# A change to a kernel

A Trainium2 kernel in raw Bass. Each change is traced through the code before it is run; then its result is given, and at the end why.

## The inputs

From the reference program:

~~~python
D_MODEL = 1024
BATCH = 1
SEQ = 256
DEPTH = 1
DEC_BATCH = 8
DEC_SEQ = 4
PAST_LEN = 2048
PAGE_SIZE = 128
ML_H = 4
ML_DK = 128
ML_DV = 128
ML_W = ML_H * ML_DV
MLSTM_CHUNK = 64
GD_H = 4
GD_DK = 128
GD_DV = 128
GD_W = GD_H * GD_DV
GD_CONV_CH = 2 * GD_H * GD_DK + GD_W
CONV_W = 4
GDN_CHUNK = 64
XA_H = 4
XA_DH = 128
XA_W = XA_H * XA_DH
MEM_LEN = 256
N_GROUPS = 4
EXPERTS_PER_GROUP = 4
N_EXPERTS = N_GROUPS * EXPERTS_PER_GROUP
TOP_K_IN_GROUP = 2
D_EXPERT = 512
EPS = 1e-6
IN_SIZES = (ML_H * ML_DK, ML_H * ML_DK, ML_W, ML_H, ML_H, ML_W,
            GD_CONV_CH, GD_H, GD_H, GD_W,
            XA_W,
            D_MODEL, D_MODEL, D_MODEL)
N_IN = sum(IN_SIZES)
kernel_name = 'hybrid_mlstm_gdn_memxattn_hmoe_step'
~~~

The reference program's inputs, by name, type and shape:

~~~text
x_prompt: float32 [1, 256, 1024]
x_sample: float32 [8, 4, 1024]
mem_prompt: float32 [1, 256, 1024]
cache_mem_k: float32 [1, 8, 256, 4, 128]
cache_mem_v: float32 [1, 8, 256, 4, 128]
state_mlstm_C: float32 [1, 8, 4, 128, 128]
state_mlstm_n: float32 [1, 8, 4, 128]
state_mlstm_m: float32 [1, 8, 4]
state_gdn_S: float32 [1, 8, 4, 128, 128]
state_gdn_conv: float32 [1, 8, 3, 1536]
norm_mix: float32 [1, 1024]
w_in: float32 [1, 1024, 7696]
b_igate: float32 [1, 4]
b_fgate: float32 [1, 4]
mlstm_norm: float32 [1, 512]
conv_w: float32 [1, 4, 1536]
a_log: float32 [1, 4]
dt_bias: float32 [1, 4]
gdn_norm: float32 [1, 128]
mem_norm: float32 [1, 1024]
w_mem_kv: float32 [1, 1024, 1024]
w_br_mlstm: float32 [1, 512, 1024]
w_br_gdn: float32 [1, 512, 1024]
w_br_xattn: float32 [1, 512, 1024]
w_out: float32 [1, 1024, 1024]
norm_ffn: float32 [1, 1024]
w_router_group: float32 [1, 1024, 4]
b_router_group: float32 [1, 4]
w_router_expert: float32 [1, 1024, 16]
b_router_expert: float32 [1, 16]
w_exp_gate: float32 [1, 16, 1024, 512]
w_exp_up: float32 [1, 16, 1024, 512]
w_exp_down: float32 [1, 16, 512, 1024]
final_norm: float32 [1024]
~~~

## The kernel

This version passes the check below. Parts that the changes do not touch are left out, as marked.

~~~python
from contextlib import ExitStack
import numpy as np
import concourse.bass as bass
from concourse import mybir
F32 = mybir.dt.float32
I32 = mybir.dt.int32
ALU = mybir.AluOpType
ACT = mybir.ActivationFunctionType
AX = mybir.AxisListType
D = 1024
KD = D // 128
SEQ, NB, DS = 256, 8, 4
NS = NB * DS
T = SEQ + NS
TILES = [(0, 128), (128, 128), (SEQ, NS)]
H, DH = 4, 128
W = H * DH
DA = DH + 1
L = 128
NP = SEQ // L
NCH = NP + NB
SUB = 64
CW = 4
CCH = 3 * W
NCT = CCH // 128
HIST = CW - 1
MEM = 256
G, EG = 4, 4
E = G * EG
SLOTS = 64
EPS = 1e-6
NEG = -1e30
RING, UNIT = 6, 4096
RING0 = 4
ATTN_SLOT = 3
NSCRAP = 40
ARENA, SMALL = 19056, 1515
QSCALE = DH ** -0.5
PASSES = -(-T // SLOTS)
LEVELS = 6
O_Q, O_K, O_V = 0, W, 2 * W
O_IF = 3 * W
O_MO = O_IF + 2 * H
O_GQKV = O_MO + W
O_GAB = O_GQKV + CCH
O_GOUT = O_GAB + 2 * H
O_XQ = O_GOUT + W
O_GATE = O_XQ + W
C_ID, C_NEGP, C_NEGS, C_LVL = 0, 128, 256, 288
C_SEL = C_LVL + LEVELS * 128
C_BROW = C_SEL + H * 128
C_BCOL = C_BROW + NB * NS
C_IOTA = C_BCOL + NB
C_TRI = C_IOTA + SLOTS
C_FIRST = C_TRI + 128
C_TID = C_FIRST + 3 * EG
# ... lines 57 to 63 stand in the diff
    t = np.zeros((128, C_ALL), np.float32)
    s, l = np.arange(128)[:, None], np.arange(128)[None, :]
    t[:, C_ID:C_ID + 128] = s == l
    t[:, C_NEGP:C_NEGP + 128] = np.where((s // L == l // L) & (s <= l), 0, NEG)
    t[:NS, C_NEGS:C_NEGS + NS] = np.where((s // DS == l // DS) & (s <= l), 0, NEG)[:NS, :NS]
    for k in range(LEVELS):
        n = 1 << k
        t[:, C_LVL + 128 * k:C_LVL + 128 * (k + 1)] = (s // n + 1 == l // n) & (l // n % 2 == 1)
    for h in range(H):
        t[h, C_SEL + 128 * h:C_SEL + 128 * (h + 1)] = 1
    for b in range(NB):
        t[:, C_BROW + NS * b:C_BROW + NS * (b + 1)] = np.arange(NS) // DS == b
        t[:, C_BCOL + b] = np.arange(128) % NS // DS == b
    t[:, C_IOTA:C_IOTA + SLOTS] = np.arange(SLOTS)
    t[:, C_TRI:C_TRI + 128] = s < l
# ... lines 79 to 84 stand in the diff
    return ap.to_broadcast(list(shape))
def build(nc, a, out):
    ctx = ExitStack()
    def sb(name, *shape):
        return ctx.enter_context(nc.sbuf_tensor(name, list(shape), F32))
    def sem(name):
        return ctx.enter_context(nc.semaphore(name))
    ring = sb("ring", 128, RING, UNIT)
    cst = sb("cst", 128, C_N)
    ones = sb("ones", 128, 128)
    hT = sb("hT", 128, KD, T)
    brT = [sb(f"brT{j}", 128, H, T) for j in range(3)]
    small = sb("small", 128, SMALL)
    arena = sb("arena", 128, ARENA)
    flag = ctx.enter_context(nc.sbuf_tensor("flag", [1, 1], I32))
    PS = ctx.enter_context(nc.psum_tensor("PS", [128, 8, 512], F32))
    ident = cst[:, C_ID:C_ID + 128]
    at = [0]
    def tiny(*shape):
        n = int(np.prod(shape[1:]))
        v = small[0:shape[0], at[0]:at[0] + n]
        at[0] += n
        assert at[0] <= SMALL
        if len(shape) == 3:
            v = v.rearrange("p (a b) -> p a b", b=shape[2])
        if len(shape) == 4:
            v = v.rearrange("p (a b c) -> p a b c", b=shape[2], c=shape[3])
        return v
    def place(start, *shape):
        n = int(np.prod(shape[1:]))
        assert start + n <= ARENA, (start, shape)
        v = arena[0:shape[0], start:start + n]
        if len(shape) == 3:
            v = v.rearrange("p (a b) -> p a b", b=shape[2])
        if len(shape) == 4:
            v = v.rearrange("p (a b c) -> p a b c", b=shape[2], c=shape[3])
        return v, start + n
    NV = 3 * KD + H + 1 + NB * H
    vecT = tiny(128, NV)
    tailT = tiny(128, NCT, HIST * (NB + 1))
    V_MIX, V_ML, V_GD, V_FFN = 0, KD, KD + H, KD + H + 1
    V_N0 = V_FFN + KD
    V_MEM = V_N0 + NB * H
    cwT = tiny(128, NCT, NB * HIST + CW)
    ss = tiny(128, 5)
    rstd = tiny(128, 5)
    gffn = tiny(128, KD)
    bias4 = tiny(H, 5)
    brb = tiny(128, 20)
# ... lines 134 to 142 left out
    COL_RS, COL_W, COL_IW, COL_EN, COL_G, COL_B, COL_EG, COL_KD = range(8)
    full = [sem(f"full{b}") for b in range(8)]
    free = [sem(f"free{b}") for b in range(8)]
    ring_full = [sem(f"ring_full{s}") for s in range(RING + 2)]
    uses, count = {}, [0] * 8
    def filled(name):
        b, n = uses[name]
        return full[b], n + 1
    def bank_of(name):
        return PS[:, uses[name][0], :]
    def freed(name):
        return free[uses[name][0]]
    dve_step, act_step = sem("dve_step"), sem("act_step")
    steps = {"dve": 0, "act": 0}
    def dstep(ins):
        steps["dve"] += 1
        ins.then_inc(dve_step, 1)
        nc.vector.wait_ge(dve_step, steps["dve"])
    def astep(ins):
        steps["act"] += 1
        ins.then_inc(act_step, 1)
        nc.scalar.wait_ge(act_step, steps["act"])
    S = {}
    def sg(name):
        if name not in S:
            S[name] = sem(name)
        return S[name]
    def taken(name):
        b, n = uses[name]
        return free[b], n + 1
    def lv(t, k):
        return LEVELS * t + k
    def spare(start, *shape):
        n = int(np.prod(shape[1:]))
        assert start + n <= (RING - RING0) * UNIT
        v = ring[0:shape[0], RING0:RING, :].rearrange("p a b -> p (a b)")[:, start:start + n]
        if len(shape) == 3:
            v = v.rearrange("p (a b) -> p a b", b=shape[2])
        if len(shape) == 4:
            v = v.rearrange("p (a b c) -> p a b c", b=shape[2], c=shape[3])
        return v, start + n
    KT, p = place(0, 128, H, MEM)
    memv, p = place(p, 128, 2, W)
    A0 = p
    xin, p = place(5828, 128, 5, D)
    memT, p = place(p, 128, KD, MEM)
    junk, p = place(p, 128, D)
    wg, p = place(p, 128, KD, 16)
    vrow, p = place(p, NV - KD, 128)
# ... lines 192 to 197 stand in the diff
    q_t, p = place(p, 128, 3, W)
    k_t, p = place(p, 128, 3, W)
    v_a, p = place(p, 128, 3, H * DA)
    mo, p = place(p, 128, 3, W)
    gout, p = place(p, 128, 3, W)
    M0 = p
    qTt, p = place(p, 128, W)
    kTt, p = place(p, 128, W)
    qwTt, p = place(p, 128, W)
    dT, p = place(p, 128, W)
    sT, p = place(p, 128, W)
    num, p = place(p, 128, W)
    Cp, p = place(p, 128, H, DA)
    k_stack, q = place(p, 128, DH)
    v_stack, _ = place(q, 128, DA)
    vblk, _ = place(M0, 128, NB, DA)
    sform, p = place(p + NB * DA + NB * NS, 128, 5, H * NS)
    rowG, _ = place(M0 + 5120, H, T)
    nrow, _ = place(M0 + 5408, NB * H + H, 128)
    gtmp, _ = place(M0 + 4608, 128, W)
    rset, _ = place(p - 640, H, T)
    early = [place(x, 128, 2, W)[0] for x in (B0, B0 + 3 * W, B0 + 6 * W, B0 + 6 * W + 3 * H * DA)]
    cvT, p = spare(0, 128, NCT, T)
    stmp, _ = spare(p, 128, 2, 4 * T)
    kT, p = spare(p, 128, W)
    qT, p = spare(p, 128, W)
    qdT, p = spare(p, 128, W)
    kbT, p = spare(p, 128, W)
    QKT, p = spare(p, 128, W)
    S0_ = p
    Cs, _ = spare((RING - RING0) * UNIT - H * NB * DA, 128, H, NB, DA)
    qwm, _ = place(M0 + NB * DA, 128, H, NB, NS)
    mixed, p = place(B0, 128, KD, T)
    sig, _ = place(p, 128, 2, T)
    B1 = p + 2 * W
    late_sig, p = place(B1 + H * NB * NS, 128, 6, T)
    assert p <= M0 - 3 * W
    mixT, _ = place(M0, 128, KD, T)
    def attn(start, *shape):
        n = int(np.prod(shape[1:]))
        assert start + n <= UNIT
        v = ring[0:shape[0], ATTN_SLOT, start:start + n]
        return (v.rearrange("p (a b) -> p a b", b=shape[2]) if len(shape) == 3 else v), start + n
    KTb, Vb = [None, None], [None] * 4
    KTb[0], p = attn(0, 128, H, MEM)
    KTb[1], p = attn(p, 128, H, MEM)
    spT, _ = attn(0, 128, 2, NB * 4 * NS)
    hcs, _ = attn(p, 128, 128)
    qm, p = attn(p, 128, H, NB * NS)
# ... lines 247 to 278 left out
    x2, p = place(ARENA - 3 * D, 128, 3, D)
# ... lines 280 to 283 left out
    xrows = nc.dram_tensor("moe_in", (2 * T, D), F32, kind="Internal").ap()
    zrows = nc.dram_tensor("moe_out", (2 * T, D), F32, kind="Internal").ap()
    slot_token = nc.dram_tensor("moe_token", (E * SLOTS, 1), mybir.dt.uint32, kind="Internal").ap()
    hT_flat = hT[:, :, :].rearrange("p a b -> p (a b)")
    PAIR_STEP = B1
    h2p, p = place(B0, 128, 3, D)
    assert p <= PAIR_STEP
    x2T = hT[:, :, :]
    hg, p = place(M0, 128, KD, 4 * SLOTS)
    assert PAIR_STEP + UNIT <= M0 and p <= ARENA - 3 * D
    xg0, p = place(UNIT, 128, D)
    assert p <= B0
    xg = [xg0, hT_flat[:, 0:D]]
    turned_w = [place(UNIT + D + T * j, 128, T)[0] for j in range(2)]
    assert UNIT + D + 2 * T <= B0
    tails = [brT[0][0:HIST * (NB + 1)].rearrange("p a b -> p (a b)")[:, 512 * g:512 * g + 512] for g in range(2)]
    tails.append(place(UNIT + D, HIST * (NB + 1), 512)[0])
    last_w = [hT_flat[:, 2 * D:2 * D + EG * SLOTS], place(B0 + 3 * D, 128, EG * SLOTS)[0],
              place(PAIR_STEP + UNIT, NS, EG * SLOTS)[0]]
    assert B0 + 3 * D + EG * SLOTS <= PAIR_STEP and PAIR_STEP + UNIT + EG * SLOTS <= M0
    yrows = ring[:, 2:4, :].rearrange("p a b -> p (a b)")[:, 0:3 * D].rearrange("p (t n) -> p t n", t=3)
    scaled = [xg[0][:, 0:512], xg[0][:, 512:1024], xg[1][:, 0:512]]
    gfin = cst[:, C_LVL + 512:C_LVL + 512 + D]
    assert C_LVL + 512 + D <= C_BCOL
    outp = [hT_flat[:, D:2 * D], brT[2][:, :, :].rearrange("p a b -> p (a b)")[:, 0:D]]
# ... lines 309 to 362 left out
    for kind, j, n in (("br", 0, 0), ("gate", 0, 0), ("gate", 0, 1), ("gate", 2, 0), ("br", 2, 0), ("gate", 2, 1),
# ... lines 364 to 367 left out
        else:
            units.append((("gate", j, n), cols_of(w_in, O_GATE + j * D + n * 512)))
# ... lines 370 to 382 left out
    GROUP = [("xT", j, (5, 6, 7, 5)[j]) for j in range(4)] + [("gu", e, e % 2) for e in range(4)]
# ... lines 384 to 422 left out
        before = UNIT_SLOT.count(s_)
# ... lines 424 to 491 left out
    def _(pe):
        def use(name, b):
            uses[name] = (b, count[b])
            if count[b]:
                pe.wait_ge(free[b], count[b])
            count[b] += 1
            return PS[:, b, :]
        def turn_rows(j, banks):
            n = NS if j == 2 else 128
            for hf, b in enumerate(banks):
                o = use(("xT", j, hf), b)
# ... lines 503 to 507 left out
        def run_ones(n):
            for _ in range(n):
                pe.matmul(PS[:, 5, 0:128], ones[:, :], ones[:, :], start=True, stop=True)
        pe.wait_ge(sg("ones"), 1)
        run_ones(9)
        pe.wait_ge(sg("id_in"), 16)
        pe.wait_ge(sg("xin3"), 16)
        turn_rows(3, (0, 1))
        pe.wait_ge(sg("mem_norm_in"), 16)
        o = use("memvec", 7)
        pe.transpose(o[:, 0:KD], memrow, ident[0:KD, 0:KD]).then_inc(full[7], 1)
        run_ones(2)
        pe.wait_ge(sg("xin4"), 16)
        turn_rows(4, (2, 3))
        pe.wait_ge(sg("vrow_in"), 16 * 5)
        o = use("vec", 6)
        pe.transpose(o[:, 0:NV - KD], vrow, ident[0:NV - KD, 0:NV - KD]).then_inc(full[6], 1)
        def samples(o, src, chunks, w, done):
            for k in range(chunks):
                for c in range(4):
                    ins = pe.matmul(o[NS * c:NS * c + NS, 0:128], src[:, k, SEQ:T], w(k)[:, 128 * c:128 * c + 128],
                                    start=(k == 0), stop=(k == chunks - 1))
            ins.then_inc(done, 1)
        def project(name, src, tiles, banks):
            pe.wait_ge(*unit_ready(name))
            for t, b in zip(tiles, banks):
                t0, n = TILES[t]
                o = use((name, t), b)
                if t == 2:
                    samples(o, src, KD, lambda k: unit(name)[:, 512 * k:512 * k + 512], full[b])
                    continue
                for k in range(KD):
                    ins = pe.matmul(o[0:n, :], src[:, k, t0:t0 + n], unit(name)[:, 512 * k:512 * k + 512],
                                    start=(k == 0), stop=(k == KD - 1))
                ins.then_inc(full[b], 1)
            unit_last[name] = (name, tiles[-1])
        oo = [use(("kvK", t), t) for t in range(2)]
        for half in range(2):
            for t in range(2):
                pe.wait_ge(*taken(("xT", 3 + t, half)))
                for k in range(4 * half, 4 * half + 4):
                    if t == 0 and k % 2 == 0:
                        pe.wait_ge(*(unit_ready("kvK") if k == 6 else (sg(f"kvK{k // 2}"), 16)))
                    ins = pe.matmul(oo[t], memT[:, k, 128 * t:128 * t + 128], unit("kvK")[:, 512 * k:512 * k + 512],
                                    start=(k == 0), stop=(k == KD - 1))
                if half:
                    ins.then_inc(full[t], 1)
        unit_last["kvK"] = ("kvK", 1)
        for j, banks in ((0, (4, 5)), (1, (7, 6)), (2, (4, 5))):
# ... lines 557 to 562 stand in the diff
            for h in range(2):
                for m in range(2):
                    ins = pe.transpose(o[:, 256 * h + 128 * m:256 * h + 128 * m + 128],
                                       memk[:, m, 128 * (2 * hf + h):128 * (2 * hf + h) + 128], ident)
            ins.then_inc(full[4 + hf], 1)
        pe.wait_ge(sg("crow_in"), 32)
        o = use("crow", 7)
        nr = NB * HIST + CW
# ... lines 571 to 584 stand in the diff
        pe.wait_ge(sg("rows"), 1)
        for j, (name, b) in enumerate((("cols", 7), ("dec", 6))):
            o = use(name, b)
            for t, (t0, n) in enumerate(TILES):
                ins = pe.transpose(o[0:n, 128 * t:128 * t + 128], STK[j][:, t0:t0 + n], ident)
            if j == 0:
                ins.then_inc(full[b], 1)
        pe.wait_ge(sg("ones"), 1)
        pe.wait_ge(sg("blk"), 1)
        pe.matmul(PS[:, 6, 384:384 + 2 * H * NCH], ones[64:64 + H, :], blk.rearrange("p j h c -> p (j h c)"),
                  start=True, stop=True).then_inc(full[6], 1)
        def in_chunks(t):
            n, m = TILES[t][1], min(L, TILES[t][1])
            return [(h, slice(c, c + m), slice(h * n + c, h * n + c + m)) for h in range(H) for c in range(0, n, m)]
        def in_blocks(t):
            n, m = TILES[t][1], min(SUB, TILES[t][1])
            return [(h, slice(c, c + m), slice(h * n + c, h * n + c + m)) for h in range(H) for c in range(0, n, m)]
        def spread_rows(name, b, row, t):
            t0, n = TILES[t]
            m = min(L, n)
            o = use(name, b)
            for h, r, hc in in_chunks(t):
                ins = pe.matmul(o[r, hc], cst[0:H, C_SEL + 128 * h:C_SEL + 128 * h + m],
                                row[:, t0 + r.start:t0 + r.stop], start=True, stop=True)
            ins.then_inc(full[b], 1)
        def turn(name, b, src, n):
            o = use(name, b)
            for h in range(H):
                ins = pe.transpose(o[:, h * n:(h + 1) * n], src[:, 128 * h:128 * h + 128], ident[0:n, 0:n])
            ins.then_inc(full[b], 1)
        def fill(k, halves=(0, 1)):
            b = 6 + k % 2
            u, c = f"g{k // 4}", k % 4
            if c == 0 and 0 in halves:
                pe.wait_ge(*unit_ready(u))
            if 0 in halves:
                use(("cv", k), b)
            o = bank_of(("cv", k))
            for kk in range(4 * halves[0], 4 * halves[-1] + 4):
                ins = pe.matmul(o[:, 0:T], unit(u)[:, 512 * kk + 128 * c:512 * kk + 128 * c + 128],
                                hT[:, kk, :], start=(kk == 0), stop=(kk == KD - 1))
            if 1 in halves:
                ins.then_inc(full[b], 1)
                unit_last[u] = ("cv", k)
        def fill_at(t, point):
            for k in FILL[t][point]:
                fill(k)
        def first_forms(t):
            n = TILES[t][1]
# ... lines 634 to 638 left out
        def query(h):
# ... lines 640 to 643 left out
            for kk in range(KD):
                ins = pe.matmul(o[:, 0:T], unit("xq")[:, 512 * kk + 128 * h:512 * kk + 128 * h + 128],
                                hT[:, kk, :], start=(kk == 0), stop=(kk == KD - 1))
# ... lines 647 to 702 left out
        for t, (t0, n) in enumerate(TILES):
# ... lines 704 to 722 left out
            for h, r, hc in in_chunks(t) if t < 2 else ():
                ins = pe.matmul(oo[h // 2][r, (h % 2) * DA:(h % 2 + 1) * DA], sx[r, hc],
                                v_a[r, t, h * DA:(h + 1) * DA], start=(h % 2 == 0), stop=(t == 0 and h % 2 == 1),
                                skip_group_check=True)
# ... lines 727 to 731 left out
            if t < 2:
                if t:
                    pe.wait_ge(*taken(("Cu", t - 1, 0)))
                    pe.wait_ge(*taken(("Cu", t - 1, 1)))
                    for h in range(H):
                        ins = pe.matmul(oo[h // 2][0:n, (h % 2) * DA:(h % 2 + 1) * DA], qwx[:, h * n:(h + 1) * n],
                                        Cp[:, h, :], start=False, stop=(h % 2 == 1), skip_group_check=True)
# ... lines 739 to 741 left out
                for h in range(H):
                    ins = pe.matmul(uu[h // 2][:, (h % 2) * DA:(h % 2 + 1) * DA],
                                    k_t[0:n, t, 128 * h:128 * h + 128], v_a[0:n, t, h * DA:(h + 1) * DA],
                                    start=(h % 2 == 0), stop=(h % 2 == 1), skip_group_check=True)
# ... lines 746 to 749 left out
            else:
                o = use(("num", t, 0), 4)
                pe.wait_ge(sg("qwm"), 1)
                for h in range(H):
                    pe.matmul(o[NS * h:NS * h + NS, 0:DA], sx[0:n, h * n:(h + 1) * n],
                              v_a[0:n, t, h * DA:(h + 1) * DA], start=True, stop=False, skip_group_check=True)
                for b in range(NB):
                    for h in range(H):
                        ins = pe.matmul(o[NS * h:NS * h + NS, 0:DA], qwm[:, h, b, :], Cs[:, h, b, :], start=False,
                                        stop=(b == NB - 1), skip_group_check=True)
# ... lines 760 to 781 left out
            else:
# ... lines 783 to 788 left out
                project("gout", hT, (0,), (7,))
# ... lines 790 to 808 left out
        project("gout", hT, (1,), (7,))
        turn_probabilities(1)
        project("gout", hT, (2,), (1,))
# ... lines 812 to 835 left out
        def gate_quarter(j, c, quarter):
# ... lines 837 to 843 left out
            for k in range(2 * quarter, 2 * quarter + 2):
                ins = pe.matmul(PS[:, b, 0:T], w[:, 512 * k + 128 * (c % 4):512 * k + 128 * (c % 4) + 128], hT[:, k, :],
# ... lines 846 to 849 left out
        def branch(j, c, b=7):
# ... lines 851 to 853 left out
            for k in range(H):
                ins = pe.matmul(o[:, 0:T], unit(("br", j))[:, D * k + 128 * c:D * k + 128 * c + 128], brT[j][:, k, :],
# ... lines 856 to 896 left out
        for t, (t0, n) in enumerate(TILES):
# ... lines 898 to 978 left out
            if t < 2:
# ... lines 980 to 982 left out
                for h in range(H):
                    ins = pe.matmul(o[:, hv[h]], Um[:, hc[h]], raw[:, 2, hv[h]], start=(h == 0),
                                    stop=(t == 0 and h == H - 1), skip_group_check=True)
                if t:
                    pe.wait_ge(*taken(("wT", t)))
                    pe.wait_ge(*taken(("So", t - 1)))
                    for h in range(H):
                        ins = pe.matmul(o[:, hv[h]], kbT[:, hc[h]], Sp[:, hv[h]], start=False, stop=(h == H - 1),
                                        skip_group_check=True)
                ins.then_inc(full[4], 1)
                part_at(t, "vn")
                if t:
                    pe.wait_ge(*taken(("qdT", t)))
                    o = use(("go", t), 1)
                    for h in range(H):
                        pe.matmul(o[:, hv[h]], qdT[:, hc[h]], Sp[:, hv[h]], start=(h == 0), stop=False,
                                  skip_group_check=True)
# ... lines 1000 to 1005 left out
                for h in range(H):
                    ins = pe.matmul(o[:, hv[h]], QKT[:, hc[h]], vn[:, hv[h]], start=(t == 0 and h == 0),
                                    stop=(h == H - 1), skip_group_check=True)
# ... lines 1009 to 1011 left out
            else:
# ... lines 1013 to 1018 left out
                for b in range(NB):
                    for h in range(H):
                        pe.matmul(o[hp[h], 0:DH], qdm[:, h, b, :], Ss[h][:, b, :], start=(b == 0), stop=False,
                                  skip_group_check=True)
                o2 = use("vn2", 4)
                for h in range(H):
                    pe.matmul(o2[hp[h], 0:DH], Um[0:n, hc[h]], raw[0:n, 2, hv[h]], start=True, stop=False,
                              skip_group_check=True)
                pe.wait_ge(sg("nwm"), 1)
                for b in range(NB):
                    for h in range(H):
                        ins = pe.matmul(o2[hp[h], 0:DH], nwm[:, h, b, :], Ss[h][:, b, :], start=False,
                                        stop=(b == NB - 1), skip_group_check=True)
# ... lines 1032 to 1034 left out
                for h in range(H):
                    ins = pe.matmul(o[hp[h], 0:DH], QKT[0:n, hc[h]], vns[:, hv[h]], start=False, stop=True,
                                    skip_group_check=True)
# ... lines 1038 to 1040 left out
        for which in rest_of(parts_done):
# ... lines 1042 to 1071 left out
        def logit_part(t, k):
            t0, n = TILES[t]
            g, m = k % 4, 32 if k < KD - 1 else 20
            return pe.matmul(bank_of(("lgT", t))[32 * g:32 * g + m, 0:n], wr_flat[:, 20 * k:20 * k + m],
                             x2T[:, k, t0:t0 + n], start=(k < 4), stop=(k >= 4), skip_group_check=True)
# ... lines 1077 to 1112 left out
        def rank_part(t, u):
            n, m = TILES[t][1], TILES[u][1]
            return pe.matmul(bank_of("late_rank" if t == 1 else "rank")[0:n, E * t:E * t + E], cst[0:n, C_TRI:C_TRI + n] if u == t else ones[0:m, 0:n],
                             msk[0:m, u, :], start=(u == 0), stop=(u == t), skip_group_check=True)
        def pick_part(t, k):
            hf, c = divmod(k, 4)
            return pe.matmul(gbank("xT", hf)[:, 128 * c:128 * c + 128],
                             h2p[:, t, 512 * hf + 128 * c:512 * hf + 128 * c + 128], pick[:, t, :],
                             start=(t == 0 and c == 0), stop=(t == 1), skip_group_check=True)
        def early_picks(chunks):
            for k in chunks:
                if k % 4 == 0:
                    pe.wait_ge(*gtaken("xT", k // 4, 0, 0))
                for t in (0, 2):
                    pick_part(t, k)
        def last_picks():
            for k in range(KD):
                ins = pick_part(1, k)
                if k % 4 == 3:
                    ins.then_inc(gfull("xT", k // 4), 1)
# ... lines 1133 to 1201 left out
        def turn_slots(pr_, p, g):
# ... lines 1203 to 1205 left out
            for hf in range(2):
                pe.wait_ge(*gtaken("xT", 2 * pr_ + hf, p, g))
                o = gbank("xT", 2 * pr_ + hf)
# ... lines 1209 to 1211 left out
                ins.then_inc(gfull("xT", 2 * pr_ + hf), 1)
# ... lines 1213 to 1302 left out
        def gate_up(e, p, g):
# ... lines 1304 to 1310 left out
            for k in range(KD):
                if e % 2 == 0 and k % 4 == 0:
                    pe.wait_ge(*moved("xT", e + k // 4, p, g))
# ... lines 1314 to 1328 left out
        def last_down(p):
# ... lines 1330 to 1333 left out
            for hf in range(2):
# ... lines 1335 to 1337 left out
                for nn in range(2):
                    for cc in range(2):
                        c = 2 * hf + cc
                        for x in range(2):
                            w = gunit("d", 2 + x, g)[:, D * c + 512 * nn:D * c + 512 * nn + 512]
                            ins = pe.matmul(gbank("dn", 2 + nn)[64 * x:64 * x + 64, :],
                                            actT[2 + x][:, 128 * cc + 64 * hf:128 * cc + 64 * hf + 64], w,
                                            start=(c == 0), stop=(c == 3), skip_group_check=True)
                    if hf:
                        ins.then_inc(gfull("dn", 2 + nn), 1)
        def down(pr_, p, g):
            for e in (2 * pr_, 2 * pr_ + 1):
                pe.wait_ge(*moved("aT", e, p, g))
            if (g, pr_) == (G - 1, 1):
                last_down(p)
                return
            for nn in range(2):
                for x in range(2):
                    pe.wait_ge(*gready("d", 2 * pr_ + x, p, g))
                pe.wait_ge(*gtaken("dn", 2 * pr_ + nn, p, g))
                o = gbank("dn", 2 * pr_ + nn)
                for c in range(4):
                    hf, cc = c // 2, c % 2
                    for x in range(2):
                        w = gunit("d", 2 * pr_ + x, g)[:, D * c + 512 * nn:D * c + 512 * nn + 512]
                        ins = pe.matmul(o[64 * x:64 * x + 64, :],
                                        actT[2 * pr_ + x][:, 128 * cc + 64 * hf:128 * cc + 64 * hf + 64], w,
                                        start=(c == 0), stop=(c == 3))
                ins.then_inc(gfull("dn", 2 * pr_ + nn), 1)
        for g in range(G):
            group(0, g)
        pe.wait_ge(sg("flag"), 1)
        most = pe.value_load(flag[0:1, 0:1], min_val=0, max_val=T)
        with pe.If(most > SLOTS):
            with pe.Fori(1, PASSES) as p:
                for g in range(G):
                    group(p, g)
    @block.sync
    def _(sp):
        def load_unit(n, name, src):
            sp.dma_start(unit(name).rearrange("p (c n) -> p c n", c=src.shape[1]), src) \
                .then_inc(ring_full[UNIT_SLOT[n]], 16)
        sp.dma_start(ident, a["table"][:, C_ID:C_ID + 128]).then_inc(sg("id_in"), 16)
        for j in (3, 4):
            sp.dma_start(xin[:, j, :], a["mem_prompt"][0, 128 * (j - 3):128 * (j - 2), :]).then_inc(sg(f"xin{j}"), 16)
        for k in range(0, KD, 2):
            sp.dma_start(unit("kvK")[:, 512 * k:512 * k + 1024].rearrange("p (c n) -> p c n", c=2),
                         units[0][1][:, k:k + 2, :]).then_inc(ring_full[0] if k == 6 else sg(f"kvK{k // 2}"), 16)
        for j, (t0, n) in enumerate(TILES):
            x = a["x_prompt"][0, t0:t0 + n, :] if j < 2 else a["x_sample"].rearrange("b s d -> (b s) d")
            sp.dma_start(xin[0:n, j, :], x).then_inc(sg(f"xin{j}"), 16)
        load_unit(1, *units[1])
        sp.dma_start(cst[:, C_NEGP:C_N], a["table"][:, C_NEGP:C_N]).then_inc(sg("cst_in"), 16)
        sp.dma_start(wg[:, :, 0:8], w_in[:, O_IF:O_IF + 8].rearrange("(c p) n -> p c n", p=128)) \
# ... lines 1392 to 1397 stand in the diff
            kind, e = G_PAIRS[g][j]
            return gfilled("gu", e, p, g) if kind == "gu" else gfilled("dn", 2 * e + 1, p, g)
        def depth_half(dst, half):
            return dst.rearrange("p (c n) -> p c n", c=KD)[:, KD // 2 * half:KD // 2 * (half + 1), :]
        def load_pair(q, p):
            first = isinstance(p, int)
            g, j = divmod(q, 6)
            kind, e = G_PAIRS[g][j]
            s_ = PAIR_SLOTS[q % NPAIR]
            if first and q == NPAIR:
                sp.wait_ge(sg("half_read"), 1)
                both = (("g", a["w_exp_gate"][0, e]), ("u", a["w_exp_up"][0, e]))
                for kd_, w in both:
                    sp.dma_start(depth_half(gunit(kd_, e, 0), 0), w.rearrange("(p c) n -> p c n", p=128)[:, 0:KD // 2, :]) \
                        .then_inc(sg("first_half"), 16)
                sp.wait_ge(*last_reader(0, p))
                for kd_, w in both:
                    sp.dma_start(depth_half(gunit(kd_, e, 0), 1), w.rearrange("(p c) n -> p c n", p=128)[:, KD // 2:, :]) \
                        .then_inc(ring_full[gslot(kd_, e, 0)], 16)
                return
            if q >= NPAIR:
                sp.wait_ge(*last_reader(q - NPAIR, p))
            elif not first and s_ == 2:
                sp.wait_ge(sg("passed"), p)
            elif not first:
                sp.wait_ge(*last_reader(q - NPAIR + 6 * G, p - 1))
            elif s_ == 4:
                sp.wait_ge(sg("Ss_out"), 16 * H)
            elif s_ == 6:
                sp.wait_ge(*filled(("hbT", 2)))
                sp.wait_ge(sg("kv_out"), 32)
            else:
                for x in (s_, s_ + 1):
                    sp.wait_ge(*filled(unit_last[units[slot_before[x]][0]]))
            for kd_, ex in ((("g", e), ("u", e)) if kind == "gu" else (("d", 2 * e), ("d", 2 * e + 1))):
                if first and (q, kd_) == (0, "u"):
                    sp.wait_ge(sg("mixed"), KD)
                w = a[{"g": "w_exp_gate", "u": "w_exp_up", "d": "w_exp_down"}[kd_]][0, EG * g + ex]
                dst = gunit(kd_, ex, g)
                if q == 6 * G - 1:
                    sp.dma_start(dst[:, 0:2 * D], down_rows(w, 0)).then_inc(sg("d_half"), 16)
                elif kd_ == "d":
                    sp.dma_start(dst.rearrange("p (h m) -> p h m", h=2),
                                 w.rearrange("(h p c) n -> p h (c n)", h=2, c=2)) \
                        .then_inc(ring_full[gslot(kd_, ex, g)], 16)
                else:
                    sp.dma_start(dst.rearrange("p (c n) -> p c n", c=8), w.rearrange("(p c) n -> p c n", p=128)) \
                        .then_inc(ring_full[gslot(kd_, ex, g)], 16)
            if q == 6 * G - 1:
                for ex in (2, 3):
                    sp.dma_start(gunit("d", ex, g)[:, 2 * D:4 * D], down_rows(a["w_exp_down"][0, EG * g + ex], 1)) \
# ... lines 1449 to 1452 left out
        for n, (name, src) in enumerate(units[2:], 2):
# ... lines 1454 to 1458 left out
            if unit_no["gout"] <= n < unit_no["gout"] + 2:
                r = T * (n - unit_no["gout"])
                sp.dma_start(zrows[r:r + T, :].rearrange("(p c) n -> p c n", p=96), bc(zrow[0:96], 96, T // 96, D)) \
# ... lines 1462 to 1480 left out
    def _(pool):
# ... lines 1482 to 1488 left out
        pool.dma_start(rset, a["table"][0:H, C_RST:C_RST + T]).then_inc(small_in, 16)
# ... lines 1490 to 1601 left out
        def gather_rows(p):
            for pr_ in range(2):
                pool.wait_ge(*gfilled("xT", 2 * pr_ + 1, p, G - 1))
# ... lines 1605 to 1616 left out
        def slots_group(p, g):
            if g == 0:
                for pr_ in () if isinstance(p, int) else range(2):
                    read_slots(pr_, p, 0)
                for pr_ in range(2):
                    pool.wait_ge(*gfilled("xT", 2 * pr_ + 1, p, 0))
                    read_slots(pr_, p, 1)
            for pr_ in range(2):
                if g + 2 < G:
                    pool.wait_ge(*gfilled("xT", 2 * pr_ + 1, p, g + 1))
# ... lines 1627 to 1664 left out
    def _(act):
# ... lines 1666 to 1675 left out
        for i, j in enumerate((3, 4, 0, 1, 2)):
# ... lines 1677 to 1679 left out
            astep(run(rstd[0:n, j:j + 1], ss[0:n, j:j + 1], ACT.Ln, scale=1.0 / D, bias=EPS))
# ... lines 1681 to 1939 left out
        for which in rest_of({"G": parts_done["G"], "B": len(BRANCHES)}):
# ... lines 1941 to 1943 left out
        def rms_x2(t, n, where):
            astep(run(where[0:n, :], x2[0:n, t, :], ACT.Square, accum_out=rst[0:n, t:t + 1]))
            astep(run(rst[0:n, t:t + 1], rst[0:n, t:t + 1], ACT.Ln, scale=1.0 / D, bias=EPS))
# ... lines 1947 to 1971 left out
        def group(p, g):
# ... lines 1973 to 1994 left out
            def norm(i, t):
# ... lines 1996 to 2001 left out
                run(rst[0:n, t:t + 1], half_ss2[0:n, t:t + 1], ACT.Ln, scale=1.0 / D, bias=half_bias[0:n, t:t + 1]) \
# ... lines 2003 to 2045 left out
                half_sigmoid(3)
                act_out(2)
                act_out(3)
                act.preload_act_table_set("natural_log_exp_and_others")
                down_out(1)
                act.wait_ge(*gfilled("dn", 3, p, g))
                run(outp[1][:, 512:1024], gbank("dn", 3), ACT.Copy).then_inc(gfree("dn", 3), 1)
                for t in range(3):
                    n = TILES[t][1]
                    act.wait_ge(*lmoved(*tokens_use(1, 0, t), p))
                    ins = run(yrows[0:n, t, 512:1024], x2[0:n, t, 0:512], ACT.Square, accum_out=half_ss[0:n, t:t + 1])
                    ins.then_inc(sg("half_ss"), 1)
                for i, t in enumerate(LAST_ORDER):
                    norm(i, t)
                first_out(0, 2)
                first_out(1, 3)
        for g in range(G):
            group(0, g)
        act.wait_ge(sg("flag"), 1)
        most = act.value_load(flag[0:1, 0:1], min_val=0, max_val=T)
        with act.If(most > SLOTS):
            with act.Fori(1, PASSES) as p:
                act.preload_act_table_set("exp_and_others")
                for g in range(G):
                    group(p, g)
    @block.vector
    def _(dve):
        tt, ts, stt = dve.tensor_tensor, dve.tensor_scalar, dve.scalar_tensor_tensor
        cp = dve.tensor_copy
        marks = [0]
        def mark(sem_, n=1):
            marks[0] = (marks[0] + 1) % NSCRAP
            dve.memset(scrap[:, marks[0]:marks[0] + 1], 0.0).then_inc(sem_, n)
        dve.wait_ge(*filled("memvec"))
        cp(vecT[:, V_MEM:V_MEM + KD], bank_of("memvec")[:, 0:KD]).then_inc(freed("memvec"), 1)
        dve.wait_ge(*taken("memvec"))
        for j in (3, 4, 0, 1, 2):
            n = NS if j == 2 else 128
            if j == 0:
                dve.wait_ge(*filled("vec"))
                cp(vecT[:, 0:NV - KD], bank_of("vec")[:, 0:NV - KD]).then_inc(freed("vec"), 1)
                dve.wait_ge(*taken("vec"))
                for i, (_, m) in enumerate(TILES):
                    dve.wait_ge(sg("rstd"), i + 1)
                    ts(xin[0:m, i, :], xin[0:m, i, :], rstd[0:m, i:i + 1], None, ALU.mult).then_inc(sg("x_norm"), 1)
            for hf in range(2):
                g0 = (V_MEM if j > 2 else V_MIX) + 4 * hf
                dst = memT[:, 4 * hf:4 * hf + 4, 128 * (j - 3):128 * (j - 2)] if j > 2 else \
                    hT[:, 4 * hf:4 * hf + 4, TILES[j][0]:TILES[j][0] + n]
# ... lines 2095 to 2100 stand in the diff
        dve.wait_ge(sg("small_in"), 16 * 9)
        dve.wait_ge(*filled("gates"))
        gt = bank_of("gates")
        dve.wait_ge(sg("ones"), 3)
        ts(ROW_Z[:, 0, :], gt[32:32 + H, 0:T], bias4[:, 1:2], None, ALU.add)
        dstep(ts(ROW_Z[:, 1, :], gt[64:64 + H, 0:T], bias4[:, 2:3], None, ALU.add))
        stt(ROW_E, ROW_Z, -1.0, ROW_Z, ALU.mult, ALU.min).then_inc(sg("rowZ"), 1)
        dstep(ts(ROW_I, gt[0:H, 0:T], bias4[:, 0:1], None, ALU.add))
        dve.wait_ge(sg("rowB"), 1)
        dstep(ts(ROW_B, ROW_B, 1.0, None, ALU.add))
        dve.reciprocal(STK_B, ROW_B).then_inc(freed("gates"), 1)
        dve.wait_ge(sg("rowL"), 1)
        dstep(stt(ROW_F, ROW_Z[:, 0, :], 0.0, ROW_E[:, 0, :], ALU.min, ALU.subtract))
        dstep(stt(ROW_A, ROW_Z[:, 1, :], 0.0, ROW_E[:, 1, :], ALU.max, ALU.add))
        dstep(ts(ROW_A, ROW_A, bias4[:, 4:5], -1.0, ALU.mult, ALU.mult))
        dve.wait_ge(sg("cst_in"), 16)
        dstep(dve.tensor_tensor_scan(ROW_BC, rset, ROW_F, 0.0, ALU.mult, ALU.add))
        dstep(dve.tensor_tensor_scan(ROW_G, rset, ROW_A, 0.0, ALU.mult, ALU.add))
        dstep(dve.tensor_tensor_scan(ROW_M[:, 0:SEQ], ROW_F[:, 0:SEQ], ROW_I[:, 0:SEQ], 0.0, ALU.add, ALU.max))
        def steps_of(r):
            return r[:, SEQ:T].rearrange("p (b s) -> p b s", b=NB)
        def chunks_of(r):
            return r[:, 0:SEQ].rearrange("p (c s) -> p c s", c=SEQ // L)
        fs, is_, ms = steps_of(ROW_F), steps_of(ROW_I), steps_of(ROW_M)
        for s in range(DS):
            dstep(tt(ms[:, :, s], m0 if s == 0 else ms[:, :, s - 1], fs[:, :, s], ALU.add))
            dstep(tt(ms[:, :, s], ms[:, :, s], is_[:, :, s], ALU.max))
        dstep(tt(ROW_RS, ROW_I, ROW_BC, ALU.subtract))
        dstep(tt(ROW_RL, ROW_BC, ROW_M, ALU.subtract))
        nch = SEQ // L
        for part, c, n in ((chunks_of, nch, L), (steps_of, NB, DS)):
            rl, rs, g, m = part(ROW_RL), part(ROW_RS), part(ROW_G), part(ROW_M)
            tt(part(ROW_W), rs, bc(rl[:, :, n - 1:n], H, c, n), ALU.add)
            tt(part(ROW_KD), bc(g[:, :, n - 1:n], H, c, n), g, ALU.subtract)
            if c == nch:
                tt(part(ROW_IW)[:, 1:, :], rl[:, 1:, :], bc(m[:, 0:c - 1, n - 1:n], H, c - 1, n), ALU.add)
                cp(part(ROW_IW)[:, 0, :], rl[:, 0, :])
            else:
                ins = tt(part(ROW_IW), rl, bc(m0.unsqueeze(2), H, c, n), ALU.add)
        ins.then_inc(sg("rowX"), 1)
        dve.wait_ge(sg("x_norm"), 3)
        for t, (t0, n) in enumerate(TILES):
            va = v_a[0:n, t, :].rearrange("p (h v) -> p h v", h=H)
            dve.wait_ge(*filled(("v", t)))
            dve.memset(va[:, :, DH:DA], 1.0)
            if t < 2:
                ins = cp(va[:, :, 0:DH], bank_of(("v", t)).rearrange("p (h v) -> p h v", h=H))
            else:
                for h in range(H):
                    ins = cp(va[:, h, 0:DH], bank_of(("v", t))[NS * h:NS * h + NS, 0:DH])
# ... lines 2151 to 2162 left out
        cp(cis.rearrange("p c (b s) -> p c b s", b=NB)[:, :, :, 0:HIST],
# ... lines 2164 to 2167 left out
        for t, (t0, n) in enumerate(TILES):
            for j, name in enumerate(("cols", "dec")):
                src = bank_of(name)[0:n, 128 * t:128 * t + 128].rearrange("p (q f) -> p q f", f=32)[:, :, 0:H]
                ins = cp(cols[0:n, t, 4 * j:4 * j + 4, :], src)
# ... lines 2172 to 2178 left out
        dstep(cp(dec, bank_of("dec")[:, 384:384 + H * NCH].rearrange("p (h c) -> p h c", h=H)))
        cp(gl, bank_of("dec")[:, 384 + H * NCH:384 + 2 * H * NCH].rearrange("p (h c) -> p h c", h=H)) \
# ... lines 2181 to 2212 left out
        for t, (t0, n) in enumerate(TILES):
# ... lines 2214 to 2220 left out
            else:
                for h in range(H):
                    cp(v_stack[NS * h:NS * h + NS, :], v_a[0:n, t, h * DA:(h + 1) * DA])
# ... lines 2224 to 2229 left out
            if t:
                dve.wait_ge(*filled(("qwT", t)))
                cp(qwx[:, 0:H * n], bank_of(("qwT", t))[:, 0:H * n]).then_inc(freed(("qwT", t)), 1)
# ... lines 2233 to 2241 left out
            def update(t):
                for g in range(2):
# ... lines 2244 to 2249 left out
                    else:
                        ins = cp(Cp[:, 2 * g:2 * g + 2, :],
# ... lines 2252 to 2254 left out
            if t < 2:
# ... lines 2256 to 2259 left out
                if t == 1:
                    cp(nst[:, NB * H:], Cp[:, :, DH]).then_inc(sg("Cp"), 1)
            else:
                dve.wait_ge(sg("Cs_in"), 16 * H)
                dstep(cp(Cs[:, :, :, DH], vecT[:, V_N0:V_N0 + NB * H].rearrange("p (b h) -> p h b", h=H)))
# ... lines 2265 to 2287 left out
                for h in range(H):
                    dve.wait_ge(*taken(("Cs", h, 2)))
                    cp(nst[:, h:NB * H:H], Cs[:, h, :, DH]).then_inc(sg("Cs"), 1)
                mark(sg("nst"), 1)
            dve.wait_ge(sg("num_in"), t + 1)
            if t < 2:
                for g in range(2):
                    cp(hs4[0:n, 0, 2 * g:2 * g + 2],
# ... lines 2296 to 2298 left out
            else:
                for h in range(H):
                    ins = cp(hs4[0:n, 0, h:h + 1], bank_of(("num", t, 0))[n * h:n * h + n, DH:DA])
# ... lines 2302 to 2318 left out
        cp(tl[:, :, 0, :], cin[:, :, SEQ:SEQ + HIST])
        cp(tl[:, :, 1:, :], cis.rearrange("p c (b s) -> p c b s", b=NB)[:, :, :, DS:DS + HIST]) \
# ... lines 2321 to 2439 left out
        for t, (t0, n) in enumerate(TILES):
# ... lines 2441 to 2452 left out
            cp(kbT[:, 0:H * n], bank_of(("kbT", t))[:, 0:H * n]).then_inc(freed(("kbT", t)), 1)
            if t:
                dve.wait_ge(*filled(("qdT", t)))
                cp(qdT[:, 0:H * n], bank_of(("qdT", t))[:, 0:H * n]).then_inc(freed(("qdT", t)), 1)
# ... lines 2457 to 2523 left out
            if t < 2:
# ... lines 2525 to 2540 left out
                else:
                    ins = cp(Sp, bank_of(("So", t)))
# ... lines 2543 to 2563 left out
        for which in rest_of(parts_done):
# ... lines 2565 to 2617 left out
        def lgT_out(t):
            t0, n = TILES[t]
            dve.wait_ge(*filled(("lgT", t)))
            cp(lgT[:, t0:t0 + n], bank_of(("lgT", t))[:, 0:n]).then_inc(sg("lgT"), 1)
# ... lines 2622 to 2664 left out
        def slots_out(pr_, p, g, halves=(0, 1)):
            for hf in halves:
                j = 2 * pr_ + hf
                dve.wait_ge(*gfilled("xT", j, p, g))
                tt(hg[:, 4 * hf:4 * hf + 4, 128 * pr_:128 * pr_ + 128], gbank("xT", j).rearrange("p (c l) -> p c l", c=4),
                   bc(gffn[:, 4 * hf:4 * hf + 4].unsqueeze(2), 128, 4, 128), ALU.mult).then_inc(gfree("xT", j), 1)
# ... lines 2671 to 2704 left out
        for t, (t0, n) in enumerate(TILES):
            ins = cp(rkm[0:n, t, :], bank_of("late_rank" if t == 1 else "rank")[0:n, E * t:E * t + E])
# ... lines 2707 to 2734 left out
        cp(flag[0:1, 0:1], rt1[0:1, 11, 0:1]).then_inc(sg("flag"), 1)
# ... lines 2736 to 2797 left out
        def down_out(pr_, p, g):
# ... lines 2799 to 2801 left out
            cp(outp[pr_][:, 512:1024], gbank("dn", 2 * pr_ + 1)).then_inc(gfree("dn", 2 * pr_ + 1), 1)
        def group(p, g, step):
# ... lines 2804 to 2850 left out
            else:
# ... lines 2852 to 2858 left out
                ts(half_bias, half_ss, 1.0 / D, EPS, ALU.mult, ALU.add).then_inc(sg("half_bias"), 1)
# ... lines 2860 to 2888 left out
_OUTS = [("y_prompt", (1, SEQ, D)), ("y_sample", (NB, DS, D)),
# ... lines 2890 to 2894 left out
def kernel(**inputs):
# ... lines 2896 to 2904 left out
    a["table"] = nc.dram_tensor("in_table", (128, C_ALL), F32, kind="ExternalInput").ap()
# ... lines 2906 to 2910 left out
~~~

## The check

Each version is built for the chip and then run in the instruction-level simulator with its race detector on. The run must end, and the outputs must be finite and agree with the reference within bounds. A version can fail by a data race, a semaphore race, a deadlock, NaN or inf, wrong values, a read of memory that it has not written, or a refusal by the build. The simulator fills memory that was never written with NaN and refuses most reads of bytes that still belong to an earlier tile. The race detector takes semaphore waits and drains, with what follows from them, as order. Queue order serves between TensorE's matmuls and transposes, except in the row-tile case below; on another engine it does not order a compute instruction's write after an earlier compute instruction's read, whatever the distance. It also counts as data races, when nothing orders them, two engines on one PSUM bank and 32-partition quadrant, reads included; two matmuls from different row tiles of one tiling mode into one bank and quadrant; and two Pool instructions in which different Q7 cores both read or both write the same 16 partitions, the cores being counted from each operand's start partition. A wait on an engine's compute instruction covers its earlier compute instructions. Most reads of SBUF or PSUM bytes last written under another tensor's name are refused, padding included.

## Change 1, to the kernel above

~~~diff
--- before.py
+++ after.py
@@ -57,7 +57,8 @@
 C_N = C_TID + 3
 C_RST = C_N
 C_Z = C_RST + T
-C_ALL = C_Z + D
+C_SUM = C_Z + D
+C_ALL = C_SUM + 128
 NONE = 4096.0
 PASS_STEPS, POOL_TICKS = 15, 20
 def constants():
@@ -79,6 +80,8 @@
     n = np.arange(T)
     t[:, C_RST:C_RST + T] = np.where(n < SEQ, n % L != 0, n % DS != 0)
     t[:, C_FIRST:C_FIRST + 3 * EG] = np.arange(3 * EG) % EG != 0
+    for c in range(4 * H):
+        t[c:128:32, C_SUM + 32 * (c // H) + c % H] = 1
     t[:, C_TID:C_TID + 3] = np.arange(128)[:, None] + 128 * np.arange(3)
     return t
 def bc(ap, *shape):
@@ -192,6 +195,8 @@
     memrow, p = place(p, KD, 128)
     crow, p = place(p, NB * HIST + CW, CCH)
     memk, p = place(p, 128, 2, W)
+    part_sum, p = place(p, 128, 128)
+    gate_parts, p = place(p, 128, T)
     cin, p = place(A0, 128, NCT, HIST + SEQ)
     cis, p = place(p, 128, NCT, NB * (HIST + DS))
     B0 = p
@@ -557,6 +562,15 @@
             pe.wait_ge(sg("x_norm"), j + 1)
             turn_rows(j, banks)
         project("kvV", memT, (0, 1), (2, 3))
+        pe.wait_ge(*taken(("xT", 2, 1)))
+        pe.wait_ge(sg("wg_in"), 48)
+        wg_flat = wg.rearrange("p c n -> p (c n)")
+        o = use("gate_parts", 6)
+        for k in range(KD):
+            g, m = k % 4, 32 if k < KD - 1 else 16
+            ins = pe.matmul(o[32 * g:32 * g + m, 0:T], wg_flat[:, 16 * k:16 * k + m], hT[:, k, :],
+                            start=(k < 4), stop=(k >= 4), skip_group_check=True)
+        ins.then_inc(full[6], 1)
         pe.wait_ge(*taken(("kvK", 1)))
         for hf in range(2):
             o = use(("KT", hf), 4 + hf)
@@ -571,14 +585,9 @@
         for c in range(NCT):
             ins = pe.transpose(o[:, c * nr:(c + 1) * nr], crow[:, 128 * c:128 * c + 128], ident[0:nr, 0:nr])
         ins.then_inc(full[7], 1)
-        pe.wait_ge(*taken(("xT", 2, 1)))
-        pe.wait_ge(sg("wg_in"), 32)
+        pe.wait_ge(*taken("gate_parts"))
         o = use("gates", 6)
-        for k in range(KD):
-            for j in range(4):
-                ins = pe.matmul(o[32 * j:32 * j + 4, 0:T], wg[:, k, 4 * j:4 * j + 4], hT[:, k, :],
-                                start=(k == 0), stop=(k == KD - 1))
-        ins.then_inc(full[6], 1)
+        pe.matmul(o[:, 0:T], part_sum, gate_parts, start=True, stop=True).then_inc(full[6], 1)
         for u, name in enumerate(("q", "k", "v", "mo")):
             b0 = 3 * (u % 2)
             project(name, hT, (0, 1, 2), (b0, b0 + 1, b0 + 2))
@@ -1392,6 +1401,7 @@
             .then_inc(sg("wg_in"), 16)
         sp.dma_start(wg[:, :, 8:16], w_in[:, O_GAB:O_GAB + 8].rearrange("(c p) n -> p c n", p=128)) \
             .then_inc(sg("wg_in"), 16)
+        sp.dma_start(part_sum, a["table"][:, C_SUM:C_SUM + 128]).then_inc(sg("wg_in"), 16)
         zrow = a["table"][:, C_Z:C_Z + D].unsqueeze(1)
         def last_reader(q, p):
             g, j = divmod(q, 6)
@@ -2095,6 +2105,8 @@
                 dve.wait_ge(*filled(("xT", j, hf)))
                 tt(dst, bank_of(("xT", j, hf))[:, 0:4 * n].rearrange("p (c l) -> p c l", c=4),
                    bc(vecT[:, g0:g0 + 4].unsqueeze(2), 128, 4, n), ALU.mult).then_inc(freed(("xT", j, hf)), 1)
+        dve.wait_ge(*filled("gate_parts"))
+        cp(gate_parts, bank_of("gate_parts")[:, 0:T]).then_inc(freed("gate_parts"), 1)
         dve.wait_ge(*filled("crow"))
         cp(cwT, bank_of("crow")[:, 0:NCT * (NB * HIST + CW)].rearrange("p (c r) -> p c r", c=NCT)) \
             .then_inc(freed("crow"), 1)
~~~

### Trace

1. Hunks in order.
- Constants: `C_SUM = C_Z + D`, and `C_ALL` grows by 128 columns.
- `constants()`: writes ones at `t[c:128:32, C_SUM + 32 * (c // H) + c % H]` for c = 0..15.
- Arena: `part_sum` [128,128] and `gate_parts` [128,288] follow `memk`.
- PE, first hunk: after `project("kvV")` come two waits, bank 6 taken as "gate_parts", and eight matmuls.
- PE, second hunk: the 32 gate matmuls become one matmul from `part_sum` and `gate_parts`, bank 6 again. The wait `wg_in` 32 goes, and `taken("gate_parts")` arrives.
- SP: a third DMA increments `wg_in`.
- DVE: a wait and a copy PSUM to `gate_parts`, before the crow copy.

2. Table. `t` has `C_ALL` columns, starts as zeros, and C_SUM lies past the zero row block C_Z..C_Z+D, so `zrow` stays zero. `cst` is sized and loaded by `C_N`, which is unchanged. For c = 0, rows 0, 32, 64, 96 get a one in column 0. For c = 6, rows 6, 38, 70, 102 get it in column 32+2 = 34. For c = 15, rows 15, 47, 79, 111 get it in column 96+3 = 99. Rows 16..31 of every quadrant stay zero.

3. Do the eight matmuls form the right partial sums? `wg_flat[:, 16 * k:16 * k + m]`: k = 0 takes columns 0..31, that is W_0 and W_1, and writes partitions 0..31 with start. Rows 0..15 hold W_0·h_0, and rows 16..31 hold W_1·h_0, which is unwanted. k = 3 takes 48..79 into partitions 96..127, start. k = 4 takes 64..95 into partitions 0..31, adding W_4·h_4 to rows 0..15. k = 6 takes 96..127, the last columns of the 128. k = 7 has m = 16, columns 112..127, into partitions 96..111. No read passes the end of `wg`. Rows 32g+c, c < 16, hold chunks g and g+4, so the four quadrants hold all eight chunks.

4. Do the start flags destroy another quadrant's sum? The Trainium skill's PSUM page says `first_mm` clears the bits of the bank only on the quadrants that the matmul writes. k = 0..3 each touch one separate quadrant, and k = 4..7 add without start. Bits in quadrant 3 are set over columns 0..287 by k = 3, so k = 7 accumulates. Its rows 112..127 keep k = 3's data. Every one of the 128 partitions was therefore written, and the DVE copy of `[:, 0:T]` reads nothing unwritten. T = 288 fp32 is 1152 bytes, inside one bank.

5. Second matmul: output row m = sum over p of part_sum[p, m]·gate_parts[p, :]. Row 34 is the sum of rows 6, 38, 70, 102, which is gate column 6. The removed code put column 4j+i at partition 32j+i: column 6 at 32+2 = 34. Same place. DVE reads `gt[0:H]`, `gt[32:32+H]`, `gt[64:64+H]` as before. The unwanted rows meet weights of zero, and they are finite because both halves of `wg` are loaded data and all of `hT` is written by DVE, so no NaN arises from 0·x. All operands are F32, contraction is 128 partitions, and the output is a slice of one bank.

6. Who writes `wg` and `part_sum` before PE reads? Three SP DMAs each add 16 to `wg_in`: 8 columns, 8 columns, part_sum. PE waits 48, which is the full count of all three. An intermediate value could not satisfy it. The removed wait for 32 belonged to the same PE stream, now placed earlier and higher. The part_sum DMA's source is [128,128] of the table and the destination shape matches.

7. Is `hT` complete at the new, earlier position? `pe.wait_ge(*taken(("xT", 2, 1)))` moved with the matmuls. It names bank 5, freed by the last DVE multiply of the j loop (order 3, 4, 0, 1, 2). A wait on it covers DVE's earlier writes of `hT`. Closed by that moved line.

8. Bank 6 count. "vec" is use 0. `("xT", 1, 1)` has banks (7, 6), so it is use 1. "gate_parts" is use 2 and waits free[6] >= 2; "gates" is use 3 and waits free[6] >= 3. Frees: vec copy, xT multiply, and the new `cp(...).then_inc(freed("gate_parts"), 1)`. DVE waits full[6] >= 3 for gate_parts and >= 4 for gates; PE gives one increment per use. The DVE stream reads `uses` after the tensor block has filled it. PE cannot write bank 6 while the copy reads, as the taken wait stands before the matmul.

9. SBUF order of `gate_parts`: the DVE copy writes, PE waits `taken("gate_parts")`, then reads. The increment sits on the copy itself, so it marks completion.

10. Could the new DVE wait close a cycle? DVE reaches it after all xT multiplies. PE reaches the eight matmuls after turn_rows 0, 1, 2 and `project("kvV")`. That needs the ring unit from SP and banks 2 and 3, freed by DVE's j = 4 work. SP's printed DMAs up to wg have no waits. PE does not need the crow copy before gate_parts: crow's transposes come later in PE, and DVE's crow wait follows its gate_parts copy. PE then waits for gate_parts at the gates only, after crow. No cycle appears.

11. Row tiles: all eight contract over 128 partitions, so they differ only in column tile. The sequence k, k+4 into one quadrant is TensorE queue order. That closes the collision question.

12. Arena overlap. xin 5828..10948, memT ..12996, junk ..14020, wg ..14148, vrow ..14276, memrow ..14404, crow ..15940, memk ..16964, part_sum ..17092, gate_parts ..17380. The limit is 19056. Sharers: M0 = 13520, so num is 16080..16592, Cp 16592..17108, k_stack ..17236, v_stack ..17365; x2 is 15984..19056. rset starts at 18396, gtmp at 18128, rowG at 18640, nrow at 18928, so the early pool load into rset is clear.

13. Are Cp and the stacks written too early? DVE writes Cp in `update` and v_stack at t = 2, both after `dve.wait_ge(*filled("gates"))`, which PE signals from the matmul that reads part_sum and gate_parts. The writer of k_stack and the loader of x2 are left out. The places of the ROW and STK buffers are also left out; nothing printed puts them at 16964..17380. x2 and k_stack overlap `memk` or follow work that derives from the gates by their role, yet that is not shown.

14. DVE neighbours: the new copy writes bytes that no adjacent DVE instruction reads, and the crow copy after it reads another bank. PE between hunks (KT, crow) uses banks 4, 5, 7, so bank 6 is undisturbed.

15. Weighing: values, flags, counts and space agree. The riskiest access is the reuse of arena 16964..17380 by later tiles; for the printed writers `dve.wait_ge(*filled("gates"))` closes it. Some aliases are unseen. The forecast is that the version passes.

Verdict before the run: it passes the check (chance of passing: 87 in 100).

### Result

The version passed the check. It also gave the right result on a Trainium2 chip.

## Why change 1 passed

A near version failed with a semaphore race:

~~~text
SemaphoreRace: PE (I-165) waits for semaphore $136 wg_in >= 32, which can be met by SP (I-4130) (incremented it to 16), SP (I-4131) (incremented it to 32) and also by SP (I-4131) (incremented it to 32), SP (I-4132) (incremented it to 48): on hardware the wait may pass after either.
~~~

From that version to this one:

~~~diff
--- before.py
+++ after.py
@@ -564,5 +564,5 @@
         project("kvV", memT, (0, 1), (2, 3))
         pe.wait_ge(*taken(("xT", 2, 1)))
-        pe.wait_ge(sg("wg_in"), 32)
+        pe.wait_ge(sg("wg_in"), 48)
         wg_flat = wg.rearrange("p c n -> p (c n)")
         o = use("gate_parts", 6)
@@ -586,5 +586,4 @@
             ins = pe.transpose(o[:, c * nr:(c + 1) * nr], crow[:, 128 * c:128 * c + 128], ident[0:nr, 0:nr])
         ins.then_inc(full[7], 1)
-        pe.wait_ge(sg("wg_in"), 48)
         pe.wait_ge(*taken("gate_parts"))
         o = use("gates", 6)
~~~

Three SP DMAs add 16 each to `wg_in`: two fill the halves of `wg`, and the third, added by this change, fills `part_sum`. The weak place is the first read of `wg`, now ahead of the KT and crow work. `pe.wait_ge(sg("wg_in"), 48)` stands before the eight matmuls. Only all three increments make 48, so both halves of `wg` have landed, and `part_sum` too, well before its own matmul.

The near version waited there for 32 and for 48 only before the `gates` matmul. Its message says that 32 can be met by I-4130 with I-4131, and also by I-4131 with I-4132. I-4132, which brings the count to 48, is the third of the three SP DMAs, the one into `part_sum`. In the second case the first half of `wg` may be missing. The DMA skill page supports this: completion is not FIFO per issuing engine, and DMAs sharing a semaphore can fill each other's count. The deciding rule is in the message and on that page; the total of 48 is in the code.

The kernel before the change waited for 32 safely, since it had only two increments.

The sum itself holds because the start matmuls k = 0..3 each touch one quadrant of bank 6, k = 4..7 accumulate, and the table's ones pick rows 0 to 15 of each quadrant. `taken("gate_parts")` orders the copy before the second matmul.

The trace in hindsight. The forecast was right. Step 6 decided it: three increments of 16, a wait for the full 48, and no intermediate value that meets it. The bank 6 counts recount to free 2 and 3, full 3 and 4, and the arena additions to 17380 of 19056. Step 13 left the writer of `k_stack`, the loader of `x2` and the places of the ROW and STK buffers open because their lines are left out. The simulator pass settles for the checker that no alias there spoils `part_sum` or `gate_parts`; the chip run gave the right result, though one right run does not prove an order.

To carry over. When a change adds a DMA to a semaphore that earlier DMAs already share, recount every wait on it: a wait for less than the new total can be met by the wrong pair, unless the uncounted increments are ordered after the wait or after the increments that it counts, even where the waiting code needs only the older transfers.
